# A change to a kernel

A Trainium2 kernel in raw Bass for eight cores. Each change is traced through the code before it is run; then its result is given, and at the end why.

## The inputs

From the reference program:

~~~python
D_MODEL = 1024
BATCH = 1
SEQ = 1024
DEPTH = 1
D_MIX = D_MODEL
CONV_WIDTH = D_MIX // 2
CONV_K = 3
ATTN_HEADS = 8
HEAD_DIM = 64
ATTN_WIDTH = ATTN_HEADS * HEAD_DIM
IDX_HEADS = 8
IDX_DIM = 64
TOPK_MAX = 256
Q_BLOCK = 128
GROUP_DIM = 64
N_GROUPS = D_MIX // GROUP_DIM
NORM_EPS = 1e-6
NEG_INF = -1e30
IN_SPLIT_SIZES = (CONV_WIDTH, CONV_WIDTH, CONV_WIDTH, CONV_WIDTH,
                  ATTN_WIDTH, ATTN_WIDTH, ATTN_WIDTH, ATTN_WIDTH,
                  IDX_HEADS * IDX_DIM, IDX_DIM, IDX_HEADS)
IN_COLS = sum(IN_SPLIT_SIZES)
kernel_name = "hybrid_shortconv_dsa_alibi_adaln"
_drawn_inputs = setup_inputs
def setup_inputs(seed: int = 0) -> dict:
    key = jax.random.key(seed)
    ks = jax.random.split(key, 12)
    f32 = jnp.float32
    x = jax.random.normal(ks[0], (BATCH, SEQ, D_MODEL), f32)
    c = jax.random.normal(ks[1], (BATCH, D_MODEL), f32)
    w_ada = jax.random.normal(ks[2], (DEPTH, D_MODEL, 3 * D_MODEL), f32) * (0.5 * D_MODEL ** -0.5)
    b_ada = jax.random.normal(ks[3], (DEPTH, 3 * D_MODEL), f32) * 0.02
    w_in = jax.random.normal(ks[4], (DEPTH, D_MODEL, IN_COLS), f32) * (D_MODEL ** -0.5)
    conv_w = jax.random.normal(ks[5], (DEPTH, CONV_K, CONV_WIDTH), f32) * (CONV_K ** -0.5)
    conv_b = jax.random.normal(ks[6], (DEPTH, CONV_WIDTH), f32) * 0.02
    idx_k_gain = 1.0 + 0.02 * jax.random.normal(ks[7], (DEPTH, IDX_DIM), f32)
    idx_k_bias = 0.02 * jax.random.normal(ks[8], (DEPTH, IDX_DIM), f32)
    mix_norm_gain = 1.0 + 0.02 * jax.random.normal(ks[9], (DEPTH, D_MIX), f32)
    w_out = jax.random.normal(ks[10], (DEPTH, D_MIX, D_MODEL), f32) * (D_MIX ** -0.5)
    final_gain = 1.0 + 0.02 * jax.random.normal(ks[11], (D_MODEL,), f32)
    return {"x": x, "c": c, "w_ada": w_ada, "b_ada": b_ada, "w_in": w_in,
            "conv_w": conv_w, "conv_b": conv_b, "idx_k_gain": idx_k_gain,
            "idx_k_bias": idx_k_bias, "mix_norm_gain": mix_norm_gain,
            "w_out": w_out, "final_gain": final_gain}
def setup_inputs(seed=0):
    import zlib
    import numpy as np
    out = dict(_drawn_inputs(seed))
    spreads = {}
    factors = {'conv_b': 8.0,
     'idx_k_gain': 4.777,
     'idx_k_bias': 5.523,
     'mix_norm_gain': 8.0,
     'final_gain': 2.824}
    for name, (base, spread) in spreads.items():
        noise = np.random.default_rng([zlib.crc32(name.encode()), seed]).standard_normal(out[name].shape)
        drawn = base * np.exp(spread * noise) if base else spread * noise
        out[name] = __import__('jax').numpy.asarray(drawn.astype(out[name].dtype))
    for name, factor in factors.items():
        out[name] = (out[name] * factor).astype(out[name].dtype)
    return out
~~~

## The kernel

This version passes the check below. Parts that the changes do not touch are left out, as marked.

~~~python
from contextlib import ExitStack
import concourse.bass as bass
from concourse import mybir
CORES = 8
P = 128
S = 1024
DM = 1024
KT = DM // P
NT = S // P
HALF = 512
HD = 64
HEADS = 8
PAIRS = HEADS // 2
GROUPS = HALF // HD
CT = HALF // P
TOPK = min(256, S // 4)
BITS = 31
EPS = 1e-6
NEG = -1e30
SLOPE = [2.0 ** (-8.0 * (i + 1) / HEADS) for i in range(HEADS)]
ATT_SCALE = HD ** -0.5
IDX_SCALE = (HD ** -0.5) * (HEADS ** -0.5)
OWN = S - P
HALO = 2
CW = P + HALO
COL = {"cb": 0, "cc": 512, "cx": 1024, "cz": 1536, "q": 2048, "k": 2560, "v": 3072, "az": 3584, "qi": 4096}
COL_KI = 4608
KIW = HD + HEADS
V_C, V_SCALE, V_SHIFT, V_CW, V_CB, V_GAIN, V_KG, V_KB, V_OWN, V_END = 0, 8, 16, 24, 36, 40, 48, 49, 50, 52
# ... lines 30 to 33 left out
ALU = mybir.AluOpType
ACT = mybir.ActivationFunctionType
SLAB = 1024
SLOTS = 5
STREAM = (["k0", "k1"] + [f"qi{i}" for i in range(4)] + ["k3"]
          + [f"{n}{i}" for n in ("az", "cz", "cb", "q") for i in range(4)] + [f"g{i}" for i in range(KT)]
          + [n for t in range(CT) for n in (f"cc{t}", f"cx{t}")] + [f"wo{i}" for i in range(3)])
APART = [f"wo{i}" for i in range(3, KT)]
PLACE = {n: i for i, n in enumerate(STREAM + APART)}
SPLIT = {n: i for i, n in enumerate(n for n in STREAM if n[0] not in "gw")}
USED = {n: i for i, n in enumerate(["k0", "k1"] + [f"qi{i}" for i in range(4)] + ["k2"] + list(SPLIT)[6:])}
TAKEN = {1: 0, 0: 1, 2: 2, 3: 3}
def build(nc, xt, xo, vecs, w_ki, w_ada, w_v, w_k2, stream, gate_bias, fgain_in, out):
    with ExitStack() as ctx:
        def sb(name, shape, dt, stack=ctx):
            return stack.enter_context(nc.sbuf_tensor(name, shape, dt))
        def ps(name, shape):
            return ctx.enter_context(nc.psum_tensor(name, shape, F32))
        def sem(name):
            return ctx.enter_context(nc.semaphore(name))
        def region(*spec):
            with ExitStack() as st:
                return [sb(name, shape, dt, st) for name, shape, dt in spec]
# ... lines 57 to 61 left out
        k_raw, k_sq, z_k, ki_s, qi2, qi_raw, _, over_first = region(
            ("k_raw", [P, S], F32), ("k_sq", [P, NT, HD], F32), ("z_k", [P, NT, HD], F32), ("ki_s", [P, S], F32R),
            ("qi2", [P, PAIRS, 2, 2, P], F32R), ("qi_raw", [P, S], F32), ("before_over", [P, S], F32),
            ("over_first", [P, S], BF16))
# ... lines 66 to 69 left out
        logit, pt, q2 = region(("logit", [P, 2, S], F32), ("pt", [P, 2, 2, S], F32R),
                               ("q2", [P, PAIRS, 2, 2, P], F32R))
# ... lines 72 to 79 left out
        (ring_raw,) = region(("ring_raw", [P, SLOTS, SLAB], F32))
        ring_lo = sb("ring_lo", [P, SLOTS, SLAB], F32R)
        ring_hi = sb("ring_hi", [P, SLOTS, SLAB], F32R)
        (h_raw,) = region(("h_raw", [P, KT, 2, CW], F32))
        h_own = sb("h_own", [P, KT, 2, CW], F32R)
        (r_all,) = region(("r_all", [P, S], F32))
        over, c_b = region(("over", [P, S], BF16), ("c_b", [P, HALF], F32))
# ... lines 87 to 89 left out
        z_gate = sb("z_gate", [P, 2, HALF], F32)
# ... lines 91 to 117 left out
        def row(t, r, width=HALF):
            return t[:, r, 0:width]
        def rows2(t, r):
            return t[:, r:r + 2, 0:HALF]
# ... lines 122 to 131 left out
        ps_p = ps("ps_p", [P, 2, HALF])
        ps_m = ps("ps_m", [P, 2, HALF])
# ... lines 134 to 162 left out
        w_used = sem("w_used")
# ... lines 164 to 188 left out
        rel_added = sem("rel_added")
# ... lines 190 to 192 left out
        z_tanh = sem("z_tanh")
        z_done = sem("z_done")
        cb_copied = sem("cb_copied")
# ... lines 196 to 201 left out
        q_scaled = sem("q_scaled")
# ... lines 203 to 252 left out
        bv_taken = sem("bv_taken")
        bv_spread = sem("bv_spread")
        bv_copied = sem("bv_copied")
        o_shifted = sem("o_shifted")
        block = ctx.enter_context(nc.Block())
        def loaded(name):
            if name in APART:
                return apart_in[APART.index(name)], 16
            i = PLACE[name]
            return w_loaded[i % SLOTS], 16 * (i // SLOTS + 1)
        def part(ring, name, **shape):
            form = "p (k n) -> p k n" if shape else None
            if name == "k2":
                slab = (k2_raw if ring is ring_raw else k2_hi if ring is ring_hi else k2_lo)[:]
            elif name in APART:
                at = APART.index(name)
                if at == 4:
                    return late_a[:, KT - 1, :].rearrange("p (k n) -> p k n", k=2)
                return (late_b[:, 2:4, HALF:S], late_b[:, 4:6, HALF:S], late_b[:, 6:8, HALF:S], late_a[:, 0:2, HALF:S])[at]
            else:
                slab = ring[:, PLACE[name] % SLOTS, :]
            return slab.rearrange(form, **shape) if form else slab
        def in_halves(t):
            return t.rearrange("p (h n) -> p h n", h=2)
        def bank_of_k(c):
            return (in_halves(ps_l[:, 1, :]), ps_p[:], ps_m[:], in_halves(ps_l[:, 1, :]))[c]
        def bank_of_score(i):
            return (ps_p[:], in_halves(ps_l[:, 0, :]), in_halves(ps_l[:, 1, :]))[i % 3]
        def sq_slot(kt):
            return 1 + (kt - 1) % 3 if kt else 0
        def own_tok(kt, a):
            return h_own[:, kt, a, HALO:CW]
        def rows_of(e):
            return slice(e * HD, (e + 1) * HD)
        def cols(half):
            return slice(half * HALF, (half + 1) * HALF)
        def bank_of_v(t):
            return ps_m[:, t, :] if t < 2 else ps_l[:, (t - 2) % 4 // 2, cols(t % 2)]
        def doubled(t):
            return t.rearrange("p (g c n) -> p g c n", c=2, n=HD)
        def ki_parts(a):
            return ps_l[:, 0, :].rearrange("p (t a n) -> p t a n", t=NT, a=2)[:, :, a, :]
        def two_pairs(t, half):
            return t[:, half, :].rearrange("p (g e n) -> p g e n", g=2, e=2)
        def groups(t):
            return t.rearrange("p (g n) -> p g n", n=HD)
        def key_view(c, e, high):
            rows = rows_of(e if high else 1 - e)
            return k_s[rows, 2 * c + e, :].rearrange("p (h n) -> p h n", h=2)
        @block.sync
        def _(sp):
            sp.dma_start(vec[:], vecs).then_inc(vec_in, 16)
            def load_x(kt):
                sp.dma_start(x_in[:, kt, :], xt[:, kt, :]).then_inc(x_loaded[kt], 16)
            def load(name):
                i = PLACE[name]
                if i >= SLOTS:
                    before = STREAM[i - SLOTS]
                    if before in SPLIT:
                        sp.wait_ge(w_used, USED[before] + 1)
                    else:
                        sp.wait_ge(gate_added, int(before[1:]) + 1)
                sp.dma_start(ring_raw[:, i % SLOTS, :], stream[i]).then_inc(w_loaded[i % SLOTS], 16)
            def load_ada(a, kt):
                if a == 1:
                    sp.wait_ge(mod_made, kt + 1)
                sp.dma_start(ada[:, kt, :], w_ada[a, kt]).then_inc(ada_in[kt], 16)
# ... lines 320 to 349 left out
            load("qi3")
            load("k3")
            for i in range(4):
                sp.wait_ge(mod_made, KT + i + 1)
                sp.dma_start(wv_raw[:, 2 * i:2 * i + 2, :], w_v[:, 2 * i:2 * i + 2, :]).then_inc(v_in[i], 16)
            for name in STREAM[PLACE["k3"] + 1:]:
                if name == "g0":
                    sp.wait_ge(gate_cleared, 1)
                    sp.dma_start(gate_part[0:1], gate_bias.rearrange("(a h n) -> a h n", a=1, h=2)).then_inc(bias_in, 16)
                if name == "wo0":
                    sp.wait_ge(v_mm, NT)
                    sp.wait_ge(selected, 1)
                    for at, apart in enumerate(APART):
# ... lines 363 to 375 left out
        def _(pool):
            G = nc.gpsimd
            steps = [0]
            def link(ins):
                steps[0] += 1
                ins.then_inc(const_step, 1)
                pool.wait_ge(const_step, steps[0])
# ... lines 383 to 392 left out
            for base in (0, -HD):
                link(G.affine_select(out=centre[:, 0, :], in_=centre[:, 0, :], compare_op=ALU.not_equal, fill=1.0 - 1.0 / HD,
                                     base=base, pattern=[[-1, HD]], channel_multiplier=1))
            def slab_low(name):
                pool.wait_ge(w_high, SPLIT[name] + 1)
                G.tensor_tensor(part(ring_lo, name), part(ring_raw, name), part(ring_hi, name).bitcast(F32),
                                ALU.subtract).then_inc(w_low, 1)
# ... lines 400 to 417 left out
            for i in range(4):
                slab_low(f"qi{i}")
            pool.wait_ge(k2_high, 1)
            G.tensor_tensor(k2_lo[:], k2_raw[:], k2_hi[:].bitcast(F32), ALU.subtract).then_inc(k2_low, 1)
            slab_low("k3")
            for i in range(4):
                pool.wait_ge(wv_high, i + 1)
                two = slice(2 * i, 2 * i + 2)
                G.tensor_tensor(wv_lo[:, two, :], wv_raw[:, two, :], wv_hi[:, two, :].bitcast(F32),
                                ALU.subtract).then_inc(wv_low, 1)
            for group in ("az", "cz", "cb"):
                for i in range(4):
                    slab_low(f"{group}{i}")
            pool.wait_ge(w_used, USED["k3"] + 1)
            pool.wait_ge(v_mm, NT // 2)
            G.memset(gate_part, 0.0).then_inc(gate_cleared, 1)
            G.iota(neg_dist, pattern=[[HALF, 2], [1, HALF]], base=-OWN, channel_multiplier=-1,
                   allow_small_or_imprecise_dtypes=True).then_inc(dist_made, 1)
            for i in range(4):
                slab_low(f"q{i}")
            pool.wait_ge(bias_in, 16)
            for k in range(KT):
                pool.wait_ge(gate_scaled, k + 1)
                if k > 0:
                    pool.wait_ge(gate_added, k)
                G.tensor_tensor(gate_part, gate_part, part(ring_raw, f"g{k}", k=2, n=HALF), ALU.add).then_inc(gate_added, 1)
            def conv_product(t):
                pool.wait_ge(conv_copied, t + 1)
                G.tensor_tensor(conv_in[:, t % 2, :, 0, :], conv_in[:, t % 2, :, 0, :], conv_in[:, t % 2, :, 1, :],
                                ALU.add).then_inc(conv_added, 1)
                pool.wait_ge(conv_added, t + 1)
                G.tensor_tensor(u[:, t * CW:(t + 1) * CW], conv_in[:, t % 2, 0, 0, :], conv_in[:, t % 2, 1, 0, :],
                                ALU.mult).then_inc(u_made, 1)
                pool.wait_ge(u_made, t + 1)
                before = u[:, t * CW:t * CW + HALO]
                G.tensor_scalar(before, before, own[:, 1:2], 0.0, ALU.mult, ALU.add).then_inc(u_clear, 1)
            def conv_taps(t):
                pool.wait_ge(u_clear, t + 1)
                pool.wait_ge(conv_first, t + 1)
                for j in range(2):
# ... lines 458 to 461 left out
                    G.tensor_scalar(tap_out, u[:, t * CW + j:t * CW + j + P], vec[:, tap:tap + 1], 0.0, ALU.mult,
                                    ALU.add).then_inc(conv_scaled, 1)
                    pool.wait_ge(conv_scaled, n + 1)
                    dst = conv_t[:, t * P:(t + 1) * P]
                    G.tensor_tensor(dst, dst, tap_out, ALU.add).then_inc(conv_tap, 1)
            for name in ("cc0", "cx0", "cc1", "cx1"):
                slab_low(name)
# ... lines 469 to 481 left out
        def _(act):
            A = nc.scalar
            act.wait_ge(vec_in, 16)
            A.activation(silu_c[:, 0, :], vec[:, V_C:V_C + KT], ACT.Tanh, scale=0.5).then_inc(silu_tanh, 1)
            def square(kt):
                act.wait_ge(x_loaded[kt], 16)
                if kt >= 4:
                    act.wait_ge(x_summed, kt - 3)
                A.activation(sq[:, sq_slot(kt), :], x_in[:, kt, :], ACT.Square).then_inc(x_sq, 1)
            def scaled_high(kt):
                act.wait_ge(mod_made, kt + 1)
                A.activation(h_hi[:, kt, :], x_in[:, kt, :], ACT.Copy, scale=mod[:, 0, kt:kt + 1]).then_inc(h_high, 1)
            def slab_high(name):
                act.wait_ge(*loaded(name))
                A.activation(part(ring_hi, name), part(ring_raw, name), ACT.Copy).then_inc(w_high, 1)
# ... lines 497 to 525 left out
            def keys_high(c):
                act.wait_ge(k_scaled, TAKEN[c] + 1)
                for e in range(2):
                    A.activation(key_view(c, e, True), bank_of_k(c)[rows_of(e), :, :], ACT.Copy).then_inc(k_high, 1)
            def own_shifted(kt):
                if kt == 0:
                    act.wait_ge(own_scaled, 1)
                act.wait_ge(mod_made, KT + kt + 1)
                A.activation(h_raw[:, kt, 0, :], h_raw[:, kt, 0, :], ACT.Identity, scale=mod[:, 0, kt:kt + 1],
                             bias=mod[:, 1, kt:kt + 1]).then_inc(own_made, 1)
            def turned_high(dst, src, turned, done):
                for half in range(2):
                    act.wait_ge(turned, half + 1)
                    A.activation(dst[:, 2 * half:2 * half + 2, :, 0, :], two_pairs(src, half), ACT.Copy).then_inc(done, 1)
            def values_weight_high(i):
                act.wait_ge(v_in[i], 16)
                act.wait_ge(mod_made, KT + 4 + i + 1)
                two = slice(2 * i, 2 * i + 2)
                A.activation(wv_hi[:, two, :], wv_raw[:, two, :], ACT.Copy).then_inc(wv_high, 1)
            def own_halves_high(a):
                act.wait_ge(own_made, 4 * a + 4)
                four = slice(4 * a, 4 * a + 4)
                A.activation(h_own[:, four, 1, :], h_raw[:, four, 0, :], ACT.Copy).then_inc(own_high, 1)
            for kt in range(4):
                own_shifted(kt)
            act.wait_ge(k_raw_made, 1)
            A.activation(ps_l[:, 0, :], silu_row[:], ACT.Copy).then_inc(silu_moved, 1)
            slab_high("qi0")
            own_halves_high(0)
# ... lines 555 to 568 left out
            act.wait_ge(ki_var, 1)
            A.activation(root_k[:, 0, :], kvar[:], ACT.Sqrt, scale=1.0 / HD, bias=eps[:, 0:1]).then_inc(ki_root, 1)
            act.wait_ge(w_used, USED["qi3"] + 1)
            A.activation(doubled(qi_raw[:]), groups(ps_p[:, 0, :]).unsqueeze(2).to_broadcast([P, HEADS, 2, HD]),
                         ACT.Copy).then_inc(qi_copied, 1)
            A.activation(shift2[:, :, 0], mod[:, 1, :], ACT.Copy).then_inc(shift_high, 1)
            act.wait_ge(ki_turned, 1)
            for half in range(2):
                A.activation(ki_s[0:HD, cols(half)], ps_l[0:HD, 0, cols(half)], ACT.Identity,
                             bias=vec[0:HD, V_KB:V_KB + 1]).then_inc(ki_high, 1)
            turned_high(qi2, ps_p, qi_turned, qi_high)
            slab_high("k3")
            for i in range(HEADS):
                act.wait_ge(scored, i + 1)
                A.activation(bank_of_score(i), bank_of_score(i), ACT.Relu).then_inc(relu_done, 1)
                if i == 0:
                    values_weight_high(0)
                if i == 3:
                    values_weight_high(1)
                if i == 5:
                    values_weight_high(2)
            values_weight_high(3)
            keys_high(2)
            for i in range(4):
                slab_high(f"az{i}")
            def value_high(t):
                act.wait_ge(v_mm, t + 1)
                if t == 0:
                    act.wait_ge(rel_added, HEADS)
                A.activation(v_s[:, t, :, 0:HD], groups(bank_of_v(t)), ACT.Copy, scale=root[:, 1, t:t + 1]).then_inc(v_high, 1)
            def gate_tanh(j, last):
                act.wait_ge(w_used, USED[last] + 1)
                A.activation(z_gate[:, j, :], ps_m[:, j, :], ACT.Tanh, scale=0.5).then_inc(z_tanh, 1)
            def gate_slab(k):
                act.wait_ge(*loaded(f"g{k}"))
                A.activation(part(ring_raw, f"g{k}"), part(ring_raw, f"g{k}"), ACT.Copy,
                             scale=silu_c[:, 2, k:k + 1]).then_inc(gate_scaled, 1)
            slab_high("cz0")
            keys_high(3)
            value_high(0)
            value_high(1)
            slab_high("cz1")
            slab_high("cz2")
            gate_tanh(0, "az3")
            slab_high("cz3")
            slab_high("cb0")
            value_high(2)
            slab_high("cb1")
            slab_high("cb2")
            gate_tanh(1, "cz3")
            slab_high("cb3")
            slab_high("q0")
            value_high(3)
            slab_high("q1")
            slab_high("q2")
            act.wait_ge(w_used, USED["cb3"] + 1)
            A.activation(c_b[:], ps_p[:, 0, :], ACT.Copy).then_inc(cb_copied, 1)
            slab_high("q3")
            value_high(4)
            for k in range(KT - 3):
                gate_slab(k)
            value_high(5)
            for k in range(KT - 3, KT):
                gate_slab(k)
            slab_high("cc0")
            slab_high("cx0")
            slab_high("cc1")
            value_high(6)
            act.wait_ge(bv_summed, 1)
            A.activation(b_v2[0:2, :], ps_p[0:2, 0, :], ACT.Copy).then_inc(bv_taken, 1)
            slab_high("cx1")
            slab_high("cc2")
            value_high(7)
            turned_high(q2, ps_m, q_turned, q_high)
            act.wait_ge(bv_spread, 1)
            A.activation(b_v, ps_p[:, 1, :], ACT.Copy).then_inc(bv_copied, 1)
            def softmax_exp(h):
                act.wait_ge(masked, h + 1)
                A.activation(logit[:, h % 2, :], logit[:, h % 2, :], ACT.Exp, scale=-1.0, bias=neg_max[:, h:h + 1],
                             accum_out=w_sum[:, h:h + 1]).then_inc(exp_done, 1)
            def conv_copy(t):
                act.wait_ge(w_used, USED[f"cx{t}"] + 1)
                if t >= 2:
                    act.wait_ge(u_made, t - 1)
                src = ps_p[:, :, 0:2 * CW]
                A.activation(conv_in[:, t % 2].rearrange("p a c n -> p a (c n)"), src, ACT.Copy).then_inc(conv_copied, 1)
            conv_copy(0)
            slab_high("cx2")
# ... lines 657 to 659 left out
            def turned_p_high(h):
                for half in range(2):
                    act.wait_ge(p_turned, 2 * h + half + 1)
                    if h >= 2:
                        act.wait_ge(pv_done, h - 1)
                    A.activation(pt[:, h % 2, 0, cols(half)], ps_l[:, 1, cols(half)], ACT.Copy).then_inc(pt_high, 1)
            def mixed(n, first, last, bank):
                act.wait_ge(y_turned, n + 1)
                for kt in range(first, last):
                    A.activation(yt[:, kt, :], bank[:, (kt - first) * P:(kt - first + 1) * P], ACT.Copy,
                                 scale=half_gain[:, kt:kt + 1]).then_inc(y_ready, 1)
            def attention_root(pr):
                act.wait_ge(var_done, 2 * (pr + 1) + (1 if pr >= 2 else 0))
                for h in (2 * pr, 2 * pr + 1):
                    last = A.activation(rs[:, 0, 1, h:h + 1], var[:, 1, h:h + 1], ACT.Sqrt, scale=1.0 / HD,
                                        bias=tiny[:, h:h + 1])
                last.then_inc(rs_root, 1)
            def conv_started(t):
                act.wait_ge(u_made, t + 1)
                A.activation(conv_t[:, t * P:(t + 1) * P], u[:, t * CW + 2:t * CW + 2 + P], ACT.Identity,
                             scale=vec[:, V_CW + 2 * CT + t:V_CW + 2 * CT + t + 1],
                             bias=vec[:, V_CB + t:V_CB + t + 1]).then_inc(conv_first, 1)
# ... lines 682 to 710 left out
        def _(dve):
            V = nc.vector
            steps = [0]
            def link(ins):
                steps[0] += 1
                ins.then_inc(dve_step, 1)
                dve.wait_ge(dve_step, steps[0])
# ... lines 718 to 723 left out
            def modulate(a, kt, silu):
                dve.wait_ge(ada_in[kt], 16 * (a + 1))
                V.tensor_tensor_reduce(ada[:, kt, :], ada[:, kt, :], silu, 1.0,
                                       vec[:, (V_SCALE, V_SHIFT)[a] + kt:(V_SCALE, V_SHIFT)[a] + kt + 1],
                                       ALU.mult, ALU.add, mod[:, a, kt:kt + 1]).then_inc(mod_made, 1)
            def sum_square(kt):
                dve.wait_ge(x_sq, kt + 1)
                if kt > 1:
                    dve.wait_ge(x_summed, kt - 1)
                V.tensor_tensor(sq[:, 0, :], sq[:, 0, :], sq[:, sq_slot(kt), :], ALU.add).then_inc(x_summed, 1)
            def scaled_low(kt):
                dve.wait_ge(h_high, kt + 1)
                V.scalar_tensor_tensor(h_lo[:, kt, :], x_in[:, kt, :], mod[:, 0, kt:kt + 1], h_hi[:, kt, :].bitcast(F32),
                                       ALU.mult, ALU.subtract).then_inc(h_low, 1)
# ... lines 738 to 758 left out
            def keys_scaled(c):
                dve.wait_ge(w_used, USED[f"k{c}"] + 1)
                V.tensor_tensor(bank_of_k(c), bank_of_k(c), in_halves(r_all[:]), ALU.mult).then_inc(k_scaled, 1)
            def keys_low(c):
                for e in range(2):
                    dve.wait_ge(k_high, 2 * TAKEN[c] + e + 1)
                    V.tensor_tensor(key_view(c, e, False), bank_of_k(c)[rows_of(e), :, :],
                                    key_view(c, e, True).bitcast(F32), ALU.subtract).then_inc(k_low, 1)
            def turned_low(dst, src, high, done):
                for half in range(2):
                    dve.wait_ge(high, half + 1)
                    two = slice(2 * half, 2 * half + 2)
                    V.tensor_tensor(dst[:, two, :, 1, :], two_pairs(src, half), dst[:, two, :, 0, :].bitcast(F32),
                                    ALU.subtract).then_inc(done, 1)
            def shift(kt, silu=silu_row[:]):
                modulate(1, kt, silu)
            def own_halves_low(a):
                dve.wait_ge(own_high, a + 1)
                four = slice(4 * a, 4 * a + 4)
                V.tensor_tensor(h_own[:, four, 0, :], h_raw[:, four, 0, :], h_own[:, four, 1, :].bitcast(F32),
                                ALU.subtract).then_inc(own_low, 1)
# ... lines 780 to 786 left out
            V.tensor_tensor(h_raw[:, :, 0, :], x_in[:, :, OWN - HALO:S],
                            r_all[:, OWN - HALO:S].unsqueeze(1).to_broadcast([P, KT, CW]), ALU.mult).then_inc(own_scaled, 1)
            dve.wait_ge(ki_mm, 1)
            dve.wait_ge(own_scaled, 1)
# ... lines 791 to 804 left out
            dve.wait_ge(ki_sq, 1)
            V.tensor_reduce(kvar[:], k_sq[:], axis=mybir.AxisListType.X, op=ALU.add).then_inc(ki_var, 1)
            dve.wait_ge(ki_root, 1)
            link(V.reciprocal(root_k[:, 1, :], root_k[:, 0, :]))
# ... lines 809 to 812 left out
            V.tensor_reduce(w_idx[:], w_parts[:].rearrange("p (c h) -> p h c", c=2), axis=mybir.AxisListType.X,
                            op=ALU.add).then_inc(wi_taken, 1)
            for half in range(2):
                dve.wait_ge(ki_high, half + 1)
                V.scalar_tensor_tensor(ki_s[HD:P, cols(half)], ps_l[0:HD, 0, cols(half)], vec[0:HD, V_KB:V_KB + 1],
                                       ki_s[0:HD, cols(half)].bitcast(F32), ALU.add, ALU.subtract).then_inc(ki_low, 1)
            turned_low(qi2, ps_p, qi_high, qi_low)
            dve.wait_ge(wi_taken, 1)
            dve.wait_ge(const_done, 1)
            dve.wait_ge(qi_low, 2)
            for i in range(HEADS):
                dve.wait_ge(relu_done, i + 1)
                if i > 0:
                    dve.wait_ge(rel_added, i)
                V.scalar_tensor_tensor(in_halves(score[:]), bank_of_score(i), w_idx[:, i:i + 1], in_halves(score[:]),
                                       ALU.mult, ALU.add).then_inc(rel_added, 1)
                if i == 5:
                    keys_scaled(2)
            dve.wait_ge(rel_added, HEADS)
            def value_low(t):
                dve.wait_ge(v_high, t + 1)
                V.scalar_tensor_tensor(v_s[:, t, :, HD:P], groups(bank_of_v(t)), root[:, 1, t:t + 1],
                                       v_s[:, t, :, 0:HD].bitcast(F32), ALU.mult, ALU.subtract).then_inc(v_low, 1)
            def gate_z(j):
                dve.wait_ge(z_tanh, j + 1)
                V.scalar_tensor_tensor(z_gate[:, j, :], z_gate[:, j, :], 1.0, ps_m[:, j, :], ALU.add,
                                       ALU.mult).then_inc(z_done, 1)
            def queries_scaled():
                dve.wait_ge(w_used, USED["q3"] + 1)
                for half in range(2):
                    four = slice(4 * half, 4 * half + 4)
                    V.tensor_tensor(doubled(q_raw[:, half, :]),
                                    groups(ps_p[:, 1, :])[:, four, :].unsqueeze(2).to_broadcast([P, 4, 2, HD]),
                                    head_scale[:, four].unsqueeze(2).unsqueeze(3).to_broadcast([P, 4, 2, HD]),
                                    ALU.mult).then_inc(q_scaled, 1)
            link(V.memset(cand[:], 0))
            def bisect(i):
                junk = over_first if i <= 2 else over
                link(V.tensor_scalar(junk[:], score[:], cand[:, 0:1].bitcast(F32), 0.0, ALU.is_ge, ALU.add,
                                     accum_out=cnt[:, 0:1]))
                lost = -1.0 if i == 0 else float(1 << (BITS - i))
                link(V.tensor_scalar(miss[:], cnt[:, 0:1], float(TOPK), lost, ALU.is_lt, ALU.mult))
                link(V.tensor_scalar(cand[:], cand[:], miss[:, 0:1], bits[:, i:i + 1], ALU.bitwise_xor, ALU.bitwise_xor))
            def shift_parted():
                dve.wait_ge(shift_high, 1)
                V.tensor_tensor(shift2[:, :, 1], mod[:, 1, :], shift2[:, :, 0].bitcast(F32), ALU.subtract).then_inc(shift_low, 1)
            between = {0: [(keys_low, 2)], 1: [(keys_scaled, 3)], 2: [(keys_low, 3)], 3: [(value_low, 0)], 5: [(value_low, 1)],
                       7: [(shift_parted,)], 8: [(gate_z, 0)], 10: [(value_low, 2)], 13: [(gate_z, 1)], 15: [(value_low, 3)],
                       21: [(value_low, 4)], 23: [(queries_scaled,)], 26: [(value_low, 5)]}
            for i in range(BITS + 1):
                bisect(i)
                for step, *of in between.get(i, []):
                    step(*of)
            dve.wait_ge(dist_made, 1)
            link(V.tensor_scalar(level[:], cand[:, 0:1].bitcast(F32), NEG / 2, None, ALU.max))
# ... lines 868 to 874 left out
            link(V.scalar_tensor_tensor(rank, score2, level[:, 0:1], equal, ALU.is_le, ALU.subtract))
            V.scalar_tensor_tensor(score2, rank, NEG, neg_dist, ALU.mult, ALU.add).then_inc(selected, 1)
            dve.wait_ge(selected, 1)
            def conv_gate():
                dve.wait_ge(conv_turned, 1)
                dve.wait_ge(cb_copied, 1)
                link(V.tensor_tensor(y_c, ps_p[:, 1, :], c_b[:], ALU.mult))
                link(V.tensor_tensor(y_sq, y_c, y_c, ALU.mult))
                V.tensor_reduce(var[:, 0, :], groups(y_sq), axis=mybir.AxisListType.X, op=ALU.add).then_inc(var_done, 1)
            def conv_norm():
                dve.wait_ge(rs_root, 1)
                link(V.reciprocal(rs[:, 1, 0, :], rs[:, 0, 0, :]))
                link(V.tensor_tensor(groups(y_c), groups(y_c), rs[:, 1, 0, :].unsqueeze(2).to_broadcast([P, GROUPS, HD]),
                                     ALU.mult))
                dve.wait_ge(z_done, 2)
                V.tensor_tensor(y_c, y_c, z_gate[:, 1, :], ALU.mult).then_inc(y_made, 1)
            def mask(h):
                dve.wait_ge(logits_done, h + 1)
                if h >= 2:
                    dve.wait_ge(p_turned, 2 * h - 2)
                V.tensor_tensor_reduce(logit[:, h % 2, :], ps_l[:, 0, :], score[:], -SLOPE[h], 3e38, ALU.add, ALU.min,
                                       neg_max[:, h:h + 1]).then_inc(masked, 1)
            def turned_p_low(h):
                for half in range(2):
                    dve.wait_ge(pt_high, 2 * h + half + 1)
                    V.tensor_tensor(pt[:, h % 2, 1, cols(half)], ps_l[:, 1, cols(half)],
                                    pt[:, h % 2, 0, cols(half)].bitcast(F32), ALU.subtract).then_inc(pt_low, 1)
            def sum_out(pr):
# ... lines 903 to 907 left out
                dst = groups(o_raw)[:, 2 * pr:2 * pr + 2, :]
                V.tensor_reduce(dst, src, axis=mybir.AxisListType.X, op=ALU.add).then_inc(o_taken, 1)
                dve.wait_ge(o_taken, pr + 1)
                dve.wait_ge(bv_copied, 1)
                for h in (2 * pr, 2 * pr + 1):
                    at = slice(h * HD, (h + 1) * HD)
                    V.scalar_tensor_tensor(o_raw[:, at], b_v[:, at], w_sum[:, h:h + 1], o_raw[:, at], ALU.mult,
                                           ALU.add).then_inc(o_shifted, 1)
                for h in (2 * pr, 2 * pr + 1):
                    at = slice(h * HD, (h + 1) * HD)
# ... lines 918 to 920 left out
            def normalise(pr):
                dve.wait_ge(rs_root, pr + 2)
                two = slice(2 * pr, 2 * pr + 2)
                link(V.reciprocal(rs[:, 1, 1, two], rs[:, 0, 1, two]))
                for h in (2 * pr, 2 * pr + 1):
                    at = slice(h * HD, (h + 1) * HD)
                    V.scalar_tensor_tensor(y_a[:, at], o_raw[:, at], rs[:, 1, 1, h:h + 1], z_gate[:, 0, at], ALU.mult,
                                           ALU.mult).then_inc(y_made, 1)
# ... lines 929 to 968 left out
        def _(pe):
            T = nc.tensor
# ... lines 971 to 976 left out
            def keys(c, kt, half, parts=(0, 1)):
                hi, lo = (part(r, f"k{c}", k=KT, n=P)[:, kt, :] for r in (ring_hi, ring_lo))
                dst = bank_of_k(c)[:, half, :]
                if 0 in parts:
                    T.matmul(dst, hi, h_hi[:, kt, cols(half)], start=(kt == 0), stop=False)
                    ins = T.matmul(dst, hi, h_lo[:, kt, cols(half)], start=False, stop=False)
                if 1 in parts:
                    ins = T.matmul(dst, lo, h_hi[:, kt, cols(half)], start=False, stop=(kt == KT - 1))
                return ins
            def index_key(kt):
                if kt == 0:
                    pe.wait_ge(ki_w_low, 1)
                pe.wait_ge(h_low, kt + 1)
                for half in range(2):
                    dst = ps_l[:, 0, cols(half)]
                    T.matmul(dst, wki_cat[:, kt, :], h_hi[:, kt, cols(half)], start=(kt == 0), stop=False)
                    last = T.matmul(dst, wki_cat[:, kt, :], h_lo[:, kt, cols(half)], start=False, stop=(kt == KT - 1))
                if kt == KT - 1:
                    last.then_inc(ki_mm, 1)
            def first_keys(c, kt):
                if kt == 0:
                    pe.wait_ge(w_low, SPLIT[f"k{c}"] + 1)
                    if c == 1:
                        pe.wait_ge(centre_done, 1)
                for half in range(2):
                    last = keys(c, kt, half)
                if kt == KT - 1:
                    last.then_inc(w_used, 1)
# ... lines 1005 to 1026 left out
            def keys_half(c, half, first=0, last=KT):
                for kt in range(first, last):
                    ins = keys(c, kt, half)
                if half == 1 and last == KT:
                    ins.then_inc(w_used, 1)
            def project_slab(group, i, dst):
                name = f"{group}{i}"
                pe.wait_ge(w_low, SPLIT[name] + 1)
                hi, lo = (part(r, name, k=2, n=HALF) for r in (ring_hi, ring_lo))
                for j in range(2):
                    kt = 2 * i + j
                    T.matmul(dst, own_tok(kt, 1), hi[:, j, :], start=(kt == 0), stop=False)
                    T.matmul(dst, own_tok(kt, 1), lo[:, j, :], start=False, stop=False)
                    last = T.matmul(dst, own_tok(kt, 0), hi[:, j, :], start=False, stop=(kt == KT - 1))
                last.then_inc(w_used, 1)
            def project(group, dst):
                for i in range(4):
                    project_slab(group, i, dst)
            def turn(dst, src, n=4):
                for t in range(n):
                    last = T.transpose(dst[:, t * P:(t + 1) * P], src[:, t * P:(t + 1) * P], ident[:])
                return last
            def turn_heads(bank, src, half, done):
                for h in range(4):
                    last = T.transpose(bank[:, half, h * P:(h + 1) * P], src[:, half, h * P:(h + 1) * P], ident[:])
                last.then_inc(done, 1)
            def keys_parts(c, half, which, first=0, last=KT):
                for kt in range(first, last):
                    ins = keys(c, kt, half, (which,))
                return ins
# ... lines 1057 to 1095 left out
            keys_parts(2, 0, 1, 0, 6)
            def value_passes(t):
                if t == 0:
                    pe.wait_ge(wv_low, 4)
                    pe.wait_ge(k_low, 6)
                elif t == 2:
                    pe.wait_ge(rel_added, HEADS)
                elif t == 4:
                    pe.wait_ge(k_low, HEADS)
                elif t >= 6:
                    pe.wait_ge(v_low, t - 3)
                tok, dst = slice(t * P, (t + 1) * P), bank_of_v(t)
                for i in range(3 * KT):
                    kt, (h, w) = i // 3, ((h_hi, wv_hi), (h_hi, wv_lo), (h_lo, wv_hi))[i % 3]
                    ins = T.matmul(dst, h[:, kt, tok], w[:, kt, :], start=(i == 0), stop=(i == 3 * KT - 1))
                ins.then_inc(v_mm, 1)
            pe.wait_ge(qi_low, 2)
            for i in range(HEADS):
                if i == 2:
                    pe.wait_ge(k_low, 4)
                if i >= 3:
                    pe.wait_ge(rel_added, i - 2)
                for half in range(2):
                    if i == 0:
# ... lines 1120 to 1128 left out
                elif i == 2:
                    keys_parts(2, 1, 1, 3, KT).then_inc(w_used, 1)
            pe.wait_ge(rel_added, 6)
            pe.wait_ge(w_low, SPLIT["k3"] + 1)
            keys_half(3, 0)
            keys_half(3, 1)
            value_passes(0)
            value_passes(1)
            pe.wait_ge(v_low, 1)
            project("az", ps_m[:, 0, :])
            value_passes(2)
            pe.wait_ge(v_low, 2)
            project("cz", ps_m[:, 1, :])
            value_passes(3)
            pe.wait_ge(rel_added, HEADS)
            project("cb", ps_p[:, 0, :])
            value_passes(4)
            project("q", ps_p[:, 1, :])
            value_passes(5)
            value_passes(6)
            pe.wait_ge(shift_low, 1)
            pe.wait_ge(cb_copied, 1)
            for kt in range(KT):
                T.matmul(ps_p[0:2, 0, :], shift2[:, kt, :], wv_hi[:, kt, :], start=(kt == 0), stop=False)
                last = T.matmul(ps_p[0:2, 0, :], shift2[:, kt, :], wv_lo[:, kt, :], start=False, stop=(kt == KT - 1))
            last.then_inc(bv_summed, 1)
            value_passes(7)
            pe.wait_ge(q_scaled, 2)
            pe.wait_ge(bv_taken, 1)
            T.matmul(ps_p[:, 1, :], ones[0:2, 0:1].to_broadcast([2, P]), b_v2[0:2, :], start=True, stop=True).then_inc(bv_spread, 1)
            pe.wait_ge(z_done, 2)
            for half in range(2):
                turn_heads(ps_m, q_raw, half, q_turned)
            def logits(h):
                if h == 0:
                    pe.wait_ge(q_low, 2)
                    pe.wait_ge(k_low, HEADS)
                    pe.wait_ge(v_low, NT)
                else:
                    pe.wait_ge(masked, h)
                for half in range(2):
                    dst = ps_l[:, 0, cols(half)]
                    T.matmul(dst, q2[:, h // 2, h % 2, 0, :], k_s[:, h, cols(half)], start=True, stop=False)
                    last = T.matmul(dst, q2[:, h // 2, h % 2, 1, :], k_s[:, h, cols(half)], start=False, stop=True)
                last.then_inc(logits_done, 1)
            def conv_slab(t, a):
                name = (f"cc{t}", f"cx{t}")[a]
                if t == 0:
                    pe.wait_ge(bv_copied, 1)
                else:
                    pe.wait_ge(conv_copied, t)
                pe.wait_ge(w_low, SPLIT[name] + 1)
                hi, lo = (part(r, name, k=KT, n=P) for r in (ring_hi, ring_lo))
                dst = ps_p[:, a, 0:2 * CW]
                for kt in range(KT):
                    T.matmul(dst, hi[:, kt, :], h_own[:, kt].rearrange("p a n -> p (a n)"), start=(kt == 0), stop=False)
                    last = T.matmul(dst[:, 0:CW], lo[:, kt, :], h_own[:, kt, 1, :], start=False, stop=(kt == KT - 1))
                last.then_inc(w_used, 1)
            conv_slab(0, 0)
            conv_slab(0, 1)
# ... lines 1189 to 1192 left out
            def turn_p(h):
                pe.wait_ge(exp_done, h + 1)
                for half in range(2):
                    if h >= 1:
                        pe.wait_ge(pt_low, 2 * h - 1 + half)
                    turn(ps_l[:, 1, cols(half)], logit[:, h % 2, cols(half)]).then_inc(p_turned, 1)
# ... lines 1199 to 1213 left out
            def project_out(kt, halves=(0, 1)):
                pe.wait_ge(*loaded(f"wo{kt}"))
                pe.wait_ge(y_ready, kt + 1)
                slab = part(ring_raw, f"wo{kt}", k=2, n=HALF)
                for half in halves:
                    last = T.matmul(ps_p[:, half, :], yt[:, kt, :], slab[:, half, :], start=(kt == 0), stop=(kt == KT - 1))
                    if kt == KT - 1:
                        last.then_inc(out_mm, 1)
# ... lines 1222 to 1260 left out
def kernel(x, c, w_ada, b_ada, w_in, conv_w, conv_b, idx_k_gain, idx_k_bias, mix_norm_gain, w_out, final_gain):
# ... lines 1262 to 1264 left out
    def tiles(w):
        return w.reshape(KT, P, -1).transpose(1, 0, 2)
    def columns(v):
        return np.asarray(v).reshape(-1, P).T
    x2, w, wa, wo = np.asarray(x)[0], tiles(np.asarray(w_in)[0]), tiles(np.asarray(w_ada)[0]), np.asarray(w_out)[0]
    k2 = w[:, :, COL["k"] + 2 * P:COL["k"] + 3 * P].reshape(P, SLAB)
    slabs = []
    for name in STREAM + APART:
        group, i = name.rstrip("0123456789"), int(name[-1])
# ... lines 1274 to 1277 left out
        elif group in ("k", "cc", "cx"):
# ... lines 1279 to 1306 left out
    ins = {n: nc.dram_tensor(n, a.shape, F32, kind="ExternalInput").ap() for n, a in maps[0].items()}
    out = nc.dram_tensor("out", (P, DM), F32, kind="ExternalOutput").ap()
# ... lines 1309 to 1313 left out
~~~

## The check

Each version is built for the chip and then run in the instruction-level simulator with its race detector on. The run must end, and the outputs must be finite and agree with the reference within bounds. A version can fail by a data race, a semaphore race, a deadlock, NaN or inf, wrong values, a read of memory that it has not written, or a refusal by the build. The simulator fills memory that was never written with NaN and refuses most reads of bytes that still belong to an earlier tile.

## Change 1, to the kernel above

~~~diff
--- before.py
+++ after.py
@@ -40,8 +40,8 @@
           + [n for t in range(CT) for n in (f"cc{t}", f"cx{t}")] + [f"wo{i}" for i in range(3)])
 APART = [f"wo{i}" for i in range(3, KT)]
 PLACE = {n: i for i, n in enumerate(STREAM + APART)}
-SPLIT = {n: i for i, n in enumerate(n for n in STREAM if n[0] not in "gw")}
-USED = {n: i for i, n in enumerate(["k0", "k1"] + [f"qi{i}" for i in range(4)] + ["k2"] + list(SPLIT)[6:])}
+SPLIT = {n: i for i, n in enumerate(n for n in STREAM if n[0] not in "gw" and n[:-1] != "q")}
+USED = {n: i for i, n in enumerate(["k0", "k1"] + [f"qi{i}" for i in range(4)] + ["k2"] + [n for n in STREAM[6:] if n[0] not in "gw"])}
 TAKEN = {1: 0, 0: 1, 2: 2, 3: 3}
 def build(nc, xt, xo, vecs, w_ki, w_ada, w_v, w_k2, stream, gate_bias, fgain_in, out):
     with ExitStack() as ctx:
@@ -353,7 +353,7 @@
                 sp.wait_ge(mod_made, KT + i + 1)
                 sp.dma_start(wv_raw[:, 2 * i:2 * i + 2, :], w_v[:, 2 * i:2 * i + 2, :]).then_inc(v_in[i], 16)
             for name in STREAM[PLACE["k3"] + 1:]:
-                if name == "g0":
+                if name == "g4":
                     sp.wait_ge(gate_cleared, 1)
                     sp.dma_start(gate_part[0:1], gate_bias.rearrange("(a h n) -> a h n", a=1, h=2)).then_inc(bias_in, 16)
                 if name == "wo0":
@@ -421,11 +421,13 @@
             G.tensor_tensor(k2_lo[:], k2_raw[:], k2_hi[:].bitcast(F32), ALU.subtract).then_inc(k2_low, 1)
             slab_low("k3")
             for i in range(4):
+                slab_low(f"az{i}")
+            for i in range(4):
                 pool.wait_ge(wv_high, i + 1)
                 two = slice(2 * i, 2 * i + 2)
                 G.tensor_tensor(wv_lo[:, two, :], wv_raw[:, two, :], wv_hi[:, two, :].bitcast(F32),
                                 ALU.subtract).then_inc(wv_low, 1)
-            for group in ("az", "cz", "cb"):
+            for group in ("cz", "cb"):
                 for i in range(4):
                     slab_low(f"{group}{i}")
             pool.wait_ge(w_used, USED["k3"] + 1)
@@ -433,8 +435,6 @@
             G.memset(gate_part, 0.0).then_inc(gate_cleared, 1)
             G.iota(neg_dist, pattern=[[HALF, 2], [1, HALF]], base=-OWN, channel_multiplier=-1,
                    allow_small_or_imprecise_dtypes=True).then_inc(dist_made, 1)
-            for i in range(4):
-                slab_low(f"q{i}")
             pool.wait_ge(bias_in, 16)
             for k in range(KT):
                 pool.wait_ge(gate_scaled, k + 1)
@@ -581,16 +581,12 @@
             for i in range(HEADS):
                 act.wait_ge(scored, i + 1)
                 A.activation(bank_of_score(i), bank_of_score(i), ACT.Relu).then_inc(relu_done, 1)
-                if i == 0:
-                    values_weight_high(0)
-                if i == 3:
-                    values_weight_high(1)
-                if i == 5:
-                    values_weight_high(2)
-            values_weight_high(3)
+                if i in (0, 3, 5):
+                    slab_high(f"az{(0, 3, 5).index(i)}")
             keys_high(2)
+            slab_high("az3")
             for i in range(4):
-                slab_high(f"az{i}")
+                values_weight_high(i)
             def value_high(t):
                 act.wait_ge(v_mm, t + 1)
                 if t == 0:
@@ -598,42 +594,42 @@
                 A.activation(v_s[:, t, :, 0:HD], groups(bank_of_v(t)), ACT.Copy, scale=root[:, 1, t:t + 1]).then_inc(v_high, 1)
             def gate_tanh(j, last):
                 act.wait_ge(w_used, USED[last] + 1)
-                A.activation(z_gate[:, j, :], ps_m[:, j, :], ACT.Tanh, scale=0.5).then_inc(z_tanh, 1)
+                A.activation(z_gate[:, j, :], ps_p[:, j, :], ACT.Tanh, scale=0.5).then_inc(z_tanh, 1)
             def gate_slab(k):
                 act.wait_ge(*loaded(f"g{k}"))
                 A.activation(part(ring_raw, f"g{k}"), part(ring_raw, f"g{k}"), ACT.Copy,
                              scale=silu_c[:, 2, k:k + 1]).then_inc(gate_scaled, 1)
             slab_high("cz0")
+            slab_high("cz1")
             keys_high(3)
+            gate_tanh(0, "az3")
             value_high(0)
-            value_high(1)
-            slab_high("cz1")
             slab_high("cz2")
-            gate_tanh(0, "az3")
             slab_high("cz3")
             slab_high("cb0")
-            value_high(2)
+            value_high(1)
+            gate_tanh(1, "cz3")
             slab_high("cb1")
             slab_high("cb2")
-            gate_tanh(1, "cz3")
             slab_high("cb3")
-            slab_high("q0")
+            value_high(2)
+            act.wait_ge(w_used, USED["cb3"] + 1)
+            A.activation(c_b[:], ps_m[:, 0, :], ACT.Copy).then_inc(cb_copied, 1)
             value_high(3)
-            slab_high("q1")
-            slab_high("q2")
-            act.wait_ge(w_used, USED["cb3"] + 1)
-            A.activation(c_b[:], ps_p[:, 0, :], ACT.Copy).then_inc(cb_copied, 1)
-            slab_high("q3")
+            for k in range(2):
+                gate_slab(k)
             value_high(4)
-            for k in range(KT - 3):
+            for k in range(2, 4):
                 gate_slab(k)
             value_high(5)
-            for k in range(KT - 3, KT):
+            for k in range(4, 6):
+                gate_slab(k)
+            value_high(6)
+            for k in range(6, KT):
                 gate_slab(k)
             slab_high("cc0")
             slab_high("cx0")
             slab_high("cc1")
-            value_high(6)
             act.wait_ge(bv_summed, 1)
             A.activation(b_v2[0:2, :], ps_p[0:2, 0, :], ACT.Copy).then_inc(bv_taken, 1)
             slab_high("cx1")
@@ -835,19 +831,19 @@
                                        v_s[:, t, :, 0:HD].bitcast(F32), ALU.mult, ALU.subtract).then_inc(v_low, 1)
             def gate_z(j):
                 dve.wait_ge(z_tanh, j + 1)
-                V.scalar_tensor_tensor(z_gate[:, j, :], z_gate[:, j, :], 1.0, ps_m[:, j, :], ALU.add,
+                V.scalar_tensor_tensor(z_gate[:, j, :], z_gate[:, j, :], 1.0, ps_p[:, j, :], ALU.add,
                                        ALU.mult).then_inc(z_done, 1)
             def queries_scaled():
                 dve.wait_ge(w_used, USED["q3"] + 1)
                 for half in range(2):
                     four = slice(4 * half, 4 * half + 4)
                     V.tensor_tensor(doubled(q_raw[:, half, :]),
-                                    groups(ps_p[:, 1, :])[:, four, :].unsqueeze(2).to_broadcast([P, 4, 2, HD]),
+                                    groups(ps_m[:, 1, :])[:, four, :].unsqueeze(2).to_broadcast([P, 4, 2, HD]),
                                     head_scale[:, four].unsqueeze(2).unsqueeze(3).to_broadcast([P, 4, 2, HD]),
                                     ALU.mult).then_inc(q_scaled, 1)
             link(V.memset(cand[:], 0))
             def bisect(i):
-                junk = over_first if i <= 2 else over
+                junk = over_first if i <= 6 else over
                 link(V.tensor_scalar(junk[:], score[:], cand[:, 0:1].bitcast(F32), 0.0, ALU.is_ge, ALU.add,
                                      accum_out=cnt[:, 0:1]))
                 lost = -1.0 if i == 0 else float(1 << (BITS - i))
@@ -856,9 +852,9 @@
             def shift_parted():
                 dve.wait_ge(shift_high, 1)
                 V.tensor_tensor(shift2[:, :, 1], mod[:, 1, :], shift2[:, :, 0].bitcast(F32), ALU.subtract).then_inc(shift_low, 1)
-            between = {0: [(keys_low, 2)], 1: [(keys_scaled, 3)], 2: [(keys_low, 3)], 3: [(value_low, 0)], 5: [(value_low, 1)],
-                       7: [(shift_parted,)], 8: [(gate_z, 0)], 10: [(value_low, 2)], 13: [(gate_z, 1)], 15: [(value_low, 3)],
-                       21: [(value_low, 4)], 23: [(queries_scaled,)], 26: [(value_low, 5)]}
+            between = {0: [(keys_low, 2)], 3: [(shift_parted,)], 5: [(keys_scaled, 3)], 7: [(keys_low, 3)], 9: [(gate_z, 0)],
+                       11: [(value_low, 0)], 14: [(value_low, 1)], 16: [(gate_z, 1)], 18: [(value_low, 2)],
+                       24: [(value_low, 3)], 26: [(queries_scaled,)], 29: [(value_low, 4)], 31: [(value_low, 5)]}
             for i in range(BITS + 1):
                 bisect(i)
                 for step, *of in between.get(i, []):
@@ -1132,31 +1128,37 @@
             pe.wait_ge(w_low, SPLIT["k3"] + 1)
             keys_half(3, 0)
             keys_half(3, 1)
+            pe.wait_ge(rel_added, 7)
+            project("az", ps_p[:, 0, :])
             value_passes(0)
             value_passes(1)
+            project("cz", ps_p[:, 1, :])
+            value_passes(2)
             pe.wait_ge(v_low, 1)
-            project("az", ps_m[:, 0, :])
-            value_passes(2)
+            project("cb", ps_m[:, 0, :])
+            value_passes(3)
             pe.wait_ge(v_low, 2)
-            project("cz", ps_m[:, 1, :])
-            value_passes(3)
-            pe.wait_ge(rel_added, HEADS)
-            project("cb", ps_p[:, 0, :])
-            value_passes(4)
-            project("q", ps_p[:, 1, :])
-            value_passes(5)
-            value_passes(6)
+            for i in range(4):
+                pe.wait_ge(*loaded(f"q{i}"))
+                for j in range(2):
+                    kt = 2 * i + j
+                    last = T.matmul(ps_m[:, 1, :], h_raw[:, kt, 0, HALO:CW], part(ring_raw, f"q{i}", k=2, n=HALF)[:, j, :],
+                                    start=(kt == 0), stop=(kt == KT - 1))
+                last.then_inc(w_used, 1)
+            for t in range(4, 7):
+                value_passes(t)
+            pe.wait_ge(z_done, 1)
             pe.wait_ge(shift_low, 1)
-            pe.wait_ge(cb_copied, 1)
             for kt in range(KT):
                 T.matmul(ps_p[0:2, 0, :], shift2[:, kt, :], wv_hi[:, kt, :], start=(kt == 0), stop=False)
                 last = T.matmul(ps_p[0:2, 0, :], shift2[:, kt, :], wv_lo[:, kt, :], start=False, stop=(kt == KT - 1))
             last.then_inc(bv_summed, 1)
             value_passes(7)
-            pe.wait_ge(q_scaled, 2)
+            pe.wait_ge(z_done, 2)
             pe.wait_ge(bv_taken, 1)
             T.matmul(ps_p[:, 1, :], ones[0:2, 0:1].to_broadcast([2, P]), b_v2[0:2, :], start=True, stop=True).then_inc(bv_spread, 1)
-            pe.wait_ge(z_done, 2)
+            pe.wait_ge(cb_copied, 1)
+            pe.wait_ge(q_scaled, 2)
             for half in range(2):
                 turn_heads(ps_m, q_raw, half, q_turned)
             def logits(h):
@@ -1174,7 +1176,7 @@
             def conv_slab(t, a):
                 name = (f"cc{t}", f"cx{t}")[a]
                 if t == 0:
-                    pe.wait_ge(bv_copied, 1)
+                    pe.wait_ge(*((bv_taken, 1), (bv_copied, 1))[a])
                 else:
                     pe.wait_ge(conv_copied, t)
                 pe.wait_ge(w_low, SPLIT[name] + 1)
~~~

### Trace

1. The diff, hunk by hunk.
 - Constants: `SPLIT` loses q0..q3; `USED` is now built from `STREAM[6:]`.
 - SP: the `gate_clear`/`gate_bias` step (`gate_cleared`, `bias_in`) moves from before `g0` to before `g4`.
 - Pool: az lows come before the `wv_lo` pieces; the q lows are removed.
 - ACT: az highs swap with `values_weight_high`; gate tanh reads `ps_p`, `c_b` comes from `ps_m[:, 0]`; value and gate slabs are reordered; the q highs go.
 - DVE: `gate_z` reads `ps_p`, `queries_scaled` reads `ps_m[:, 1]`; `over_first` serves i <= 6; `between` is rescheduled.
 - PE: az and cz go to `ps_p`, cb to `ps_m[:, 0]`; q is one matmul per kt from `h_raw` and `ring_raw` into `ps_m[:, 1]`; the waits around `bv` change.
 - `conv_slab(0, 0)` waits on `bv_taken`, `conv_slab(0, 1)` on `bv_copied`.

2. Does the `USED` numbering shift? Old `list(SPLIT)[6:]` began at k3 and held az, cz, cb, q, cc, cx. The new list takes `STREAM[6:]` without g and w, which is the same list. The filter `n[:-1] != "q"` keeps "qi0", whose prefix is "qi". So k3 = 7, az0..3 = 8..11, cz = 12..15, cb = 16..19, q = 20..23. PE increments `w_used` in that order: k2, k3, az, cz, cb, q. The numbers agree.
 `SPLIT` shrinks for cc and cx by four, matching the four removed q increments each of `w_high` and `w_low`. Pool and ACT both run az before cz before cb, so those counts agree too.

3. Who else uses membership in `SPLIT`? The SP loader, which the diff does not touch: `if before in SPLIT: sp.wait_ge(w_used, USED[before] + 1)`, `else: sp.wait_ge(gate_added, int(before[1:]) + 1)`. Stream places are k0 0, k1 1, qi 2..5, k3 6, az 7..10, cz 11..14, cb 15..18, q 19..22, g 23..30, cc0 31. With `SLOTS` = 5:
 - q0 (19) has before = cz3, in `SPLIT`: `w_used` >= 16.
 - g0 (23) has before = cb3, in `SPLIT`: `w_used` >= 20.
 - g1 (24) has before = q0, no longer in `SPLIT`: the else branch gives `gate_added` >= int("0") + 1 = 1.
 - g2 has q1: `gate_added` >= 2. g3 has q2: 3. g4 has q3: 4.
 - g5 has g0: `gate_added` >= 1.
 The parse raises no build error, because "q0"[1:] is "0". What is lost is the wait for the q matmul, and what is gained is a wait on the gate sum.

4. Can `gate_added` reach 1 while SP stands at g1? The only printed increment is on Pool: `pool.wait_ge(bias_in, 16)`, then for k = 0 `pool.wait_ge(gate_scaled, 1)`, then the add with `.then_inc(gate_added, 1)`. So the first add needs `bias_in` = 16.
 The DMA that raises `bias_in` is on SP inside the same loop, now under `if name == "g4"`. The loop visits g0, g1, g2, g3, g4 in order. SP issues g0 and then, inside `load("g1")`, waits for `gate_added` >= 1. The bias DMA is three names further on in SP's own program. Pool waits for the bias, SP waits for Pool. Neither can move. With the old position before g0 the bias would have been issued first.

5. Does the run get as far as that point?
 - az: SP loads az0 after the wv pieces; ACT raises az0..az2 at i = 0, 3, 5 of the relu loop; Pool splits them after k3. `project("az", ps_p[:, 0, :])` waits `rel_added` 7; score 6 is the last user of `ps_p` (6 % 3 = 0), score 7 uses `ps_l[:, 0]`.
 - `keys_high(2)` waits for `keys_scaled(2)`, issued after DVE's i = 5 accumulate. `values_weight_high(i)` then follows, and Pool makes `wv_low` = 4.
 - `value_passes(0)` needs `wv_low` 4 and `k_low` 6. `keys_low(2)` is at bisect 0, after ACT's `keys_high(2)`.
 - `keys_scaled(3)` at bisect 5 needs `w_used` 8, raised by `keys_half(3, 1)`; `keys_high(3)` then feeds `keys_low(3)` at 7.
 - ACT's `gate_tanh(0)` needs `w_used` of az3, then `gate_z(0)` at bisect 9 takes `z_tanh` 1. `value_low(0)` at 11 and `value_low(1)` at 14 release PE's cb and q through `v_low` 1 and 2.
 - `gate_cleared` needs `v_mm` 4, which `value_passes(3)` gives; it comes after cb on PE, and cb's lows precede it on Pool.
 No earlier cycle appears in the printed lines, so SP reaches g1 or the run is already stuck.

6. After g0, what do the others do? ACT's `gate_slab(0)` scales g0, making `gate_scaled` 1. `gate_slab(1)` waits `loaded("g1")`, place 24, slot 4, count 16 * 5 = 80; the DMA is never issued. Pool stays on `bias_in`. ACT then never reaches `value_high(4)`, so DVE stops at `value_low(4)`, and PE stops at `value_passes(7)` or before, on `v_low` 4 or an earlier wait. All five queues stand still.

7. PSUM moves: do tenants overlap? cb enters `ps_m[:, 0]` after `v_low` 1, once ACT and DVE finished value 0; q enters `ps_m[:, 1]` after `v_low` 2. The `bv` matmul into `ps_p[0:2, 0]` waits `z_done` 1, after both readers of az. The spread into `ps_p[:, 1]` waits `z_done` 2. The turning into `ps_m` waits `cb_copied` and `q_scaled` 2. These close.

8. `over_first` to i <= 6: `over` follows the `r_all` region at what appears to be the same start, and `keys_scaled(3)` reads `r_all` at bisect 5. `over` is first written at i = 7, after it on the same engine, with `link` waits between. The `over_first` neighbours in the left-out allocations cannot be checked.

9. Is `h_raw` still the full h when q reads it? `region` closes its stack at once, and `h_own = sb(...)` has the same shape directly after it, so the two most likely share bytes. `own_halves_low` writes `h_own[:, four, 0, :]`, the place of `h_raw[:, four, 0, :]`, with the difference raw minus high. Then the q matmul would multiply by the low part alone and q would be badly wrong. This rests on the allocator handing out the released space, and its effect would show only in a comparison after the run ends.

10. Ranking. The SP and Pool cycle of steps 3 and 4 holds on every schedule and stops the run before any output is written. The likely wrong q of step 9 cannot be compared, as the run never ends. No unordered access was found ahead of the stop. The forecast is a deadlock: SP at `load("g1")` on `gate_added`, Pool on `bias_in`.

Verdict before the run: it deadlocks (chance of passing: 2 in 100).

### Result

The version read memory that it had not written, or went out of bounds.

~~~text
RuntimeError: Attempt to read data for sbuf tensor h_raw (id: 45) accessed memory that's potentially conflicting with
  - h_own (line 49, 
~~~

## Trying a fix

Step 9: the read of `h_raw` (id 45) is likely the q matmul's; line 49, in the cut message, belongs to `h_own`. Both of its parts, times raw q, supply h without more space. Steps 3 and 4 also hold: the loader must test `USED`, which still names q0 to q3.

~~~diff
--- before.py
+++ after.py
@@ -309,5 +309,5 @@
                 if i >= SLOTS:
                     before = STREAM[i - SLOTS]
-                    if before in SPLIT:
+                    if before in USED:
                         sp.wait_ge(w_used, USED[before] + 1)
                     else:
@@ -1143,6 +1143,8 @@
                 for j in range(2):
                     kt = 2 * i + j
-                    last = T.matmul(ps_m[:, 1, :], h_raw[:, kt, 0, HALO:CW], part(ring_raw, f"q{i}", k=2, n=HALF)[:, j, :],
-                                    start=(kt == 0), stop=(kt == KT - 1))
+                    slab = part(ring_raw, f"q{i}", k=2, n=HALF)[:, j, :]
+                    for a in (1, 0):
+                        last = T.matmul(ps_m[:, 1, :], own_tok(kt, a).bitcast(F32), slab, start=(kt == 0 and a == 1),
+                                        stop=(kt == KT - 1 and a == 0))
                 last.then_inc(w_used, 1)
             for t in range(4, 7):
~~~

High plus low restores h, and both parts are already ordered before PE by the earlier projections. With `USED`, g1 to g4 wait for `w_used` 21 to 24, so SP reaches the bias DMA before g4 and Pool can add. The counts of `w_used` stay the same and no space is added. The remaining risk is `over_first`, now written up to i = 6, against left-out neighbours, or the bitcast view as a matmul operand. Chance of passing: 83 in 100.

The patched version passed the check.

The run confirms that the two edits together pass; neither was tested alone, and the patched version was not run on a chip. They cure the fault: q reads what `h_own` holds, and the loader waits for the q matmuls. Given up is one matmul per `kt`, now two; q still needs no split slab. That both parts are ordered before PE rests on a left-out wait for `own_low`.

## Why change 1 failed

`region` closes its own stack, so the space of `h_raw` is released for later allocations, and once a later tenant has written a byte of a tensor so released, the simulator refuses most reads of that byte through the released tensor, unless the tensor itself writes it again first. Before the change, q read `own_tok`, that is `h_own`, and each printed reader of `h_raw` takes its bytes no later than the instruction that writes `h_own` over them. The message names the two tensors and no instruction; the q matmul is the one reader of `h_raw` that change 1 adds.

The loader has a rule of its own: before it refills a slot, it must wait for the last use of the slab that it overwrites. For the raw q slabs that use is the matmul counted in `w_used`.

A chip would be harmed by the refused read: by the code, half 0 holds `h_raw` minus its rounded high part, so q would be computed from the remainder (not run).

The trace in hindsight. Step 9 found the cause, but closed it as showing "only in a comparison after the run ends", and step 10 ranked it below the cycle. The check's own text, that most reads of bytes that still belong to an earlier tile are refused, points to a stop at the read itself. By the printed order, PE's q matmul needs `loaded("q0")`, which waits for `w_used` 16 (cz3), and `v_low` 2. Neither needs `gate_added`. The read comes while other queues can still move, so it stops the run before a hang is declared.

The cycle in steps 3 and 4 holds on the printed lines, but no run showed it: the failing run ended at the read, and the patched version no longer has the cycle.

Step 6 is false about PE. `value_high(3)` precedes `gate_slab(1)`, so `v_low` reaches 4 and `value_passes(7)` can run. PE would stop at `pe.wait_ge(bv_taken, 1)`.

To carry over. When a change adds a late read of a tensor made by `region`, check which later `sb` allocation takes its released bytes and is written before that read. A refused read ends the run where it happens, so rank it against a deadlock by which is met first. When a name leaves a table such as `SPLIT`, check every test of membership in it.
